# A change to a kernel

A Trainium2 kernel in Tile. Each change is traced through the code before it is run; then its result is given, and at the end why.

## The inputs

From the reference program:

~~~python
D_MODEL = 1024
BATCH = 1
SEQ = 2048
DEPTH = 1
CHUNK = 64
D_MIX = D_MODEL
SWA_HEAD_DIM = 64
SWA_HEADS = (D_MIX // 2) // SWA_HEAD_DIM
SWA_KV_HEADS = 2
SWA_WIDTH = SWA_HEADS * SWA_HEAD_DIM
SWA_KV_WIDTH = SWA_KV_HEADS * SWA_HEAD_DIM
WINDOW = 128
WINDOW_CHUNKS = WINDOW // CHUNK
HGRN_HEAD_DIM = 128
HGRN_WIDTH = D_MIX - SWA_WIDTH
HGRN_HEADS = HGRN_WIDTH // HGRN_HEAD_DIM
IN_SIZES = (SWA_WIDTH, SWA_KV_WIDTH, SWA_KV_WIDTH,
            HGRN_WIDTH, HGRN_WIDTH, HGRN_WIDTH, HGRN_WIDTH)
D_IN = sum(IN_SIZES)
IN_SPLITS = [int(v) for v in np.cumsum(IN_SIZES)[:-1]]
MEM_LEN = 256
XATTN_HEADS = 4
XATTN_HEAD_DIM = D_MODEL // XATTN_HEADS
D_FF = ((8 * D_MODEL // 3 + 255) // 256) * 256
RMS_EPS = 1e-6
NEG_INF = -1e30
kernel_name = "hymba_swa_sink_hgrn2_xattn_layer"
_drawn_inputs = setup_inputs
def setup_inputs(seed: int = 0) -> dict:
    key = jax.random.key(seed)
    ks = jax.random.split(key, 24)
    f32 = jnp.float32
    def nrm(k, shape, scale):
        return jax.random.normal(k, shape, f32) * scale
    def gain(k, shape):
        return 1.0 + 0.05 * jax.random.normal(k, shape, f32)
    return {
        "x": nrm(ks[0], (BATCH, SEQ, D_MODEL), 1.0),
        "mem": nrm(ks[1], (BATCH, MEM_LEN, D_MODEL), 1.0),
        "w_in": nrm(ks[2], (DEPTH, D_MODEL, D_IN), D_MODEL ** -0.5),
        "sinks": nrm(ks[3], (DEPTH, SWA_HEADS), 0.5),
        "hgrn_lb": nrm(ks[4], (DEPTH + 1, HGRN_WIDTH), 0.1),
        "hgrn_onorm": gain(ks[5], (DEPTH, HGRN_HEAD_DIM)),
        "w_out": nrm(ks[6], (DEPTH, D_MIX, D_MODEL), D_MIX ** -0.5),
        "g_mix_pre": gain(ks[7], (DEPTH, D_MODEL)),
        "g_mix_post": gain(ks[8], (DEPTH, D_MODEL)),
        "g_mem": gain(ks[9], (DEPTH, D_MODEL)),
        "g_x_pre": gain(ks[10], (DEPTH, D_MODEL)),
        "g_x_post": gain(ks[11], (DEPTH, D_MODEL)),
        "wq_x": nrm(ks[12], (DEPTH, D_MODEL, D_MODEL), D_MODEL ** -0.5),
        "wk_x": nrm(ks[13], (DEPTH, D_MODEL, D_MODEL), D_MODEL ** -0.5),
        "wv_x": nrm(ks[14], (DEPTH, D_MODEL, D_MODEL), D_MODEL ** -0.5),
        "wo_x": nrm(ks[15], (DEPTH, D_MODEL, D_MODEL), D_MODEL ** -0.5),
        "g_ffn_pre": gain(ks[16], (DEPTH, D_MODEL)),
        "g_ffn_post": gain(ks[17], (DEPTH, D_MODEL)),
        "w_gate": nrm(ks[18], (DEPTH, D_MODEL, D_FF), D_MODEL ** -0.5),
        "w_up": nrm(ks[19], (DEPTH, D_MODEL, D_FF), D_MODEL ** -0.5),
        "w_down": nrm(ks[20], (DEPTH, D_FF, D_MODEL), D_FF ** -0.5),
    }
def setup_inputs(seed=0):
    import zlib
    import numpy as np
    out = dict(_drawn_inputs(seed))
    spreads = {}
    factors = {'sinks': 8.0, 'hgrn_lb': 5.468}
    for name, (base, spread) in spreads.items():
        noise = np.random.default_rng([zlib.crc32(name.encode()), seed]).standard_normal(out[name].shape)
        drawn = base * np.exp(spread * noise) if base else spread * noise
        out[name] = __import__('jax').numpy.asarray(drawn.astype(out[name].dtype))
    for name, factor in factors.items():
        out[name] = (out[name] * factor).astype(out[name].dtype)
    return out
~~~

## The kernel

This version passes the check below. Parts that the changes do not touch are left out, as marked.

~~~python
import contextlib
import itertools
import numpy as np
import concourse.bacc as _bacc
import concourse.bass as bass
import concourse.tile as tile
from concourse import bass_utils, mybir
from concourse.masks import make_identity
F32 = mybir.dt.float32
F32R = mybir.dt.float32r
I32 = mybir.dt.int32
AF = mybir.ActivationFunctionType
ALU = mybir.AluOpType
AX = mybir.AxisListType
P = 128
T = 2048
D = 1024
M = 256
DIN = 2816
DFF = 2816
KT = D // P
NFF = DFF // P
NB = 2
TB = T // NB
NPB = TB // P
NT = T // P
EPS = 1e-6
BIG = 1e30
C_KA, C_VA, C_QH, C_FH, C_IH, C_GH = 512, 640, 768, 1280, 1792, 2304
def f32(ap):
    return ap.bitcast(F32)
def tc_pool(tc, name):
    return tc.tile_pool(name=name, bufs=2, space=bass.MemoryType.PSUM, reuse_waits="tile")
FOUR = {k: (k, 2) for k in "gtsh"}
MOST = dict(g=("m", 6), t=("m", 6), s=("s", 2), h=("s", 2))
class Layer:
    def __init__(self, tc, I, out):
        self.tc = tc
        self.nc = tc.nc
        self.I = I
        self.out = out
    def small(self, role, w=1):
        self._n += 1
        return self.sm.tile([P, w], F32, tag=role, name=f"{role}_{self._n}")
    def io_tile(self, tag):
        self._n += 1
        return self.io.tile([P, D], F32, tag=tag, name=f"{tag}_{self._n}", bufs=3 if tag == "x" else 2)
    def banks(self, at, name, **bufs):
        self.psum = at.enter_context(tc_pool(self.tc, name))
        self.kinds = bufs
    def bank(self, kind):
        self._n += 1
        tag, bufs = self.kinds[kind]
        return self.psum.tile([P, 512], F32, tag=tag, name=f"ps{tag}_{self._n}", bufs=bufs)
    def load(self, dst, src):
        self.nc.sync.dma_start(dst, src)
    def store(self, dst, src):
        self.nc.sync.dma_start(dst, src)
    def gain_tile(self):
        self._n += 1
        return self.gp.tile([P, D], F32, tag="g", name=f"g_{self._n}")
    def extra_tile(self):
        self._n += 1
        return self.st_pool.tile([P, D], F32, tag="extra", name=f"extra_{self._n}", bufs=1)
    def gain(self, ap):
        g = self.gain_tile()
        self.load(g, ap[0:1, :].broadcast_to([P, D]))
        return g
# ... lines 69 to 81 left out
    def pre_norm(self, h, g, in_place=False):
        nc = self.nc
        u = self.io_tile("u")
        ss = self.small("n_s")
        nc.scalar.activation(u, h, AF.Square, accum_out=ss)
        r = self.rstd([ss], D, "n")
        if in_place:
            u = h
        nc.vector.scalar_tensor_tensor(u, h, r, g, ALU.mult, ALU.mult)
        return u
    def transpose_split(self, u, hi_of, lo_of, kinds="sh"):
        nc = self.nc
        for q in range(2):
            ps = self.bank(kinds[q])
            for j in range(4):
                k = 4 * q + j
                nc.tensor.transpose(ps[:, j * P:(j + 1) * P], u[:, k * P:(k + 1) * P], self.ident)
            pv = ps.rearrange("p (j t) -> p j t", j=4)
            nc.scalar.activation(hi_of(q), pv, AF.Copy)
            nc.vector.tensor_tensor(lo_of(q), pv, f32(hi_of(q)), ALU.subtract)
    def raw_tile(self):
        self._n += 1
        return self.wp.tile([P, D], F32, tag="raw", name=f"raw_{self._n}", bufs=3)
    def split_tiles(self):
        self._n += 1
        hi = self.wp.tile([P, D], F32R, tag="hi", name=f"whi_{self._n}", bufs=2)
        lo = self.wp.tile([P, D], F32R, tag="lo", name=f"wlo_{self._n}", bufs=2)
        return hi, lo
    def split(self, raw, hi, lo, engine="P"):
        self.split2(raw, hi, lo, engine)
    def wcols(self, w, c0, engine="P"):
        raw = self.raw_tile()
        self.load(raw.rearrange("p (k c) -> p k c", k=KT), w[:, c0:c0 + P].rearrange("(k p) c -> p k c", p=P))
        hi, lo = self.split_tiles()
        self.split(raw, hi, lo, engine)
        return (hi.rearrange("p (k c) -> p k c", k=KT), lo.rearrange("p (k c) -> p k c", k=KT))
    def mm3(self, ps, pairs):
        nc = self.nc
        n = len(pairs)
        for i, ((ah, al), (bh, bl)) in enumerate(pairs):
            nc.tensor.matmul(ps, ah, bh, start=(i == 0), stop=False)
            nc.tensor.matmul(ps, ah, bl, start=False, stop=False)
            nc.tensor.matmul(ps, al, bh, start=False, stop=(i == n - 1))
    def run(self):
        tc, nc, I = self.tc, self.nc, self.I
# ... lines 127 to 140 left out
        with (
            tc.tile_pool(name="cst", bufs=1) as self.cst,
            tc.tile_pool(name="sm", bufs=3, **kw) as self.sm,
            tc.tile_pool(name="edge", bufs=1, side="right") as edge,
        ):
            self.consts()
            for pool in (self.cst, edge):
                nc.gpsimd.memset(pool.tile([P, 24], F32, name="pad"), 0.0)
            with (
                tc.tile_pool(name="gp", bufs=1, **kw) as self.gp,
                tc.tile_pool(name="big", bufs=4, **kw) as self.big,
            ):
                self.mix()
    def mix(self):
        tc, I = self.tc, self.I
        kw = dict(reuse_waits="tile")
        with contextlib.ExitStack() as left:
            def pool(name, at, **k):
                return at.enter_context(tc.tile_pool(name=name, bufs=1, **k, **kw))
            self.mc = pool("mc", left)
            self.r_x = self.cst.tile([P, NT], F32, name="r_x")
            with (
                tc.tile_pool(name="t1", bufs=3, **kw) as self.ts,
                tc.tile_pool(name="t2", bufs=3, **kw) as self.tb,
                tc.tile_pool(name="s1", bufs=2, side="right", **kw) as self.st_pool,
# ... lines 166 to 174 left out
            with tc.tile_pool(name="sw", bufs=1, side="right", **kw) as self.sw:
# ... lines 176 to 192 left out
            with tc.tile_pool(name="xp", bufs=1, side="right", **kw) as self.xp:
# ... lines 194 to 202 left out
            with (
                tc.tile_pool(name="t3", bufs=3, **kw) as self.ts,
                tc.tile_pool(name="t4", bufs=3, **kw) as self.tb,
                tc.tile_pool(name="s3", bufs=2, side="right", **kw) as self.st_pool,
# ... lines 207 to 212 left out
    def consts(self):
        nc = self.nc
        self.ident = self.cst.tile([P, P], F32, name="ident")
        make_identity(nc, self.ident)
        self.mhalf = self.cst.tile([P, 8], F32, name="mhalf")
        nc.vector.memset(self.mhalf, -0.5)
    def fold_cross(self):
        nc, ph = self.nc, self.xp
        gx = ph.tile([P, KT], F32, name="gx")
# ... lines 222 to 224 left out
        mT = [ph.tile([P, KT, M], F32R, name=f"mT{i}") for i in range(2)]
        raw_tile, split_tiles = self.raw_tile, self.split_tiles
        def projected(w):
            dst = [ph.tile([P, KT, M], F32R, tag=f"kv{i}", name=f"kv{i}_{self._n}") for i in range(2)]
            for j in range(KT):
                wh, wl = self.wcols(w, j * P, "A")
                ps = self.bank("sh"[j % 2])[:, :M]
                self.mm3(ps, [((wh[:, k, :], wl[:, k, :]), (mT[0][:, k, :], mT[1][:, k, :])) for k in range(KT)])
                nc.scalar.activation(dst[0][:, j, :], ps, AF.Copy)
                nc.vector.tensor_tensor(dst[1][:, j, :], ps, f32(dst[0][:, j, :]), ALU.subtract)
                yield dst
# ... lines 236 to 287 left out
    def mix_consts(self):
        nc, ph = self.nc, self.mc
        I = self.I
        lb = ph.tile([P, 2, 4], F32, name="lb")
# ... lines 292 to 295 left out
        nc.scalar.activation(t, d, AF.Tanh, scale=0.5)
        self.fa = ph.tile([P, 4], F32, name="fa")
        self.fb = ph.tile([P, 4], F32, name="fb")
        nc.vector.tensor_scalar(self.fa, t, 0.25, 0.75, ALU.mult, ALU.add)
        nc.vector.tensor_scalar(self.fb, t, -0.25, 0.25, ALU.mult, ALU.add)
        self.sink = ph.tile([P, 8], F32, name="sink")
        self.load(self.sink, I["sinks"][0:1, :].broadcast_to([P, 8]))
        self.nsink = ph.tile([P, 8], F32, name="nsink")
        nc.vector.tensor_scalar_mul(self.nsink, self.sink, -1.0)
        on = ph.tile([P, 1], F32, name="on_raw")
        self.load(on, I["hgrn_onorm"].rearrange("r p -> p r"))
        self.onorm = ph.tile([P, 1], F32, name="onorm")
        nc.vector.tensor_scalar_mul(self.onorm, on, 0.5)
        self.reset = ph.tile([P, 8, 64], F32, name="reset")
        nc.vector.memset(self.reset, 1.0)
        nc.vector.memset(self.reset[:, :, 0:1], 0.0)
        self.dl = ph.tile([P, 4, T // 64 + 1], F32, name="dl")
        nc.vector.memset(self.dl[:, :, 0:1], 0.0)
        self.G = ph.tile([P, NT, 4, 2], F32, name="G")
        self.G1 = ph.tile([P, NT, 4], F32, name="G1")
    def zero_tiles(self):
        nc, ph = self.nc, self.hg
        self.wmask = self.sw.tile([P, M], F32, name="wmask")
# ... lines 319 to 321 left out
        cm = self.io.tile([P, P], F32, tag="u", name="cm", bufs=2)
# ... lines 323 to 325 left out
        self.cmask = ph.tile([P, P], I32, name="cmask")
        nc.vector.tensor_copy(self.cmask, cm)
        self.atz = []
        for i in range(2):
            a = ph.tile([P, 4, P], F32, name=f"atz{i}")
# ... lines 331 to 333 left out
        self.W = ph.tile([P, 4, P], F32, tag="W", name="W0", bufs=3)
        nc.gpsimd.memset(self.W, 0.0)
    ORDER = [(4, 5), (0, 1), (2, 3)] + [(10 + h, 6 + h) for h in range(4)] + [(c, c + 1) for c in range(14, 22, 2)]
    def pair_tile(self):
        self._n += 1
        return self.st_pool.tile([P, 2, D], F32, tag="pair", name=f"pair_{self._n}", bufs=5)
    def normed(self, x, junk):
        nc = self.nc
        ss = self.small("n_s")
        nc.scalar.activation(junk, x, AF.Square, accum_out=ss)
        r = self.rstd([ss], D, "n")
        nc.vector.scalar_tensor_tensor(x, x, r, self.g_mix, ALU.mult, ALU.mult)
    def in_first(self):
        nc, I = self.nc, self.I
        stage = []
        def x_loads(s, tiles):
            if tiles[0] == 0:
                stage.append(self.tb.tile([P, 4, D], F32, tag="T", name=f"x0_{s}", bufs=3))
            for i in tiles:
                self.load(stage[s][:, i, :], I["x"][(4 * s + i) * P:(4 * s + i + 1) * P, :])
                if s + i == 0:
                    self.g_mix = self.gain(I["g_mix_pre"])
        x_loads(0, (0, 1))
        junk = self.tb.tile([P, 4, D], F32, tag="T", name="x0_j", bufs=3)
        T, raw = {}, {}
        key = {(0, 0): 1, (1, 0): 2, (0, 1): 8, (1, 1): 3}
        def flipped(s, i, kinds):
            x = stage[s][:, i, :]
            self.normed(x, junk[:, i, :])
            banks = []
            for q in range(2):
                ps = self.bank(kinds[q])
                for j in range(4):
                    k = 4 * q + j
                    nc.tensor.transpose(ps[:, j * P:(j + 1) * P], x[:, k * P:(k + 1) * P], self.ident)
                banks.append(ps.rearrange("p (j t) -> p j t", j=4))
            return banks
        def copied(s, i, banks):
            for q in range(2):
                nc.scalar.activation(raw[q, s][:, :, i * P:(i + 1) * P], banks[q], AF.Copy)
        def parts(s, i, q):
            o = slice(i * P, (i + 1) * P)
            return T[key[q, s]][:, 0, :, o], T[key[q, s]][:, 1, :, o]
        def first(i, kinds):
            banks = flipped(0, i, kinds)
            for q in range(2):
                hi, lo = parts(0, i, q)
                nc.scalar.activation(hi, banks[q], AF.Copy)
                nc.vector.tensor_tensor(lo, banks[q], f32(hi), ALU.subtract)
            return banks
        def later(i):
            banks = flipped(1, i, "sh")
            copied(1, i, banks)
            for q in range(2):
                self.split2(raw[q, 1][:, :, i * P:(i + 1) * P], *parts(1, i, q), "P")
# ... lines 389 to 392 left out
        for q in range(2):
            for s in range(2):
                T[key[q, s]] = self.big.tile([P, 2, 4, 512], F32R, tag="big", name=f"u0_{q}{s}")
        second = {}
        def fetch():
            for s in range(2):
                for q in range(2):
                    r = self.pair_tile().rearrange("p a d -> p (a d)").rearrange("p (k t) -> p k t", k=4)
                    self.load(r, self.un_d[4 * q:4 * q + 4, :, s * 512:(s + 1) * 512].rearrange("k p t -> p k t"))
                    second[q, s] = r
                    yield
# ... lines 404 to 408 left out
        phases = self.phases([(lambda i, j, a, n: raw[i, j][:, a:a + n, :], 4, blocks, None, {})], T)
        next(phases)
        x_loads(1, range(4))
        b0 = first(0, "sh")
        b1 = first(1, "gt")
        next(phases)
        b2 = first(2, "gt")
        copied(0, 0, b0)
# ... lines 417 to 419 left out
        copied(0, 3, b3)
        next(phases)
        for i in range(4):
            later(i)
        self.mix_consts()
        for _ in phases:
            pass
        for _ in get:
            pass
        u = []
        for s in range(2):
            u.append([])
            for q in range(2):
                self._n += 1
                t = self.big.tile([P, 2, 4, 512], F32R, tag="big", name=f"u1_{q}{s}")
# ... lines 435 to 439 left out
    def in_block(self, ca, cb, beside, get, between):
        nc, w = self.nc, self.I["w_in"]
        z, x = [], []
        def load(t, j):
            if between and j:
                between()
            for i, c in enumerate((ca, cb)):
                self.load(t[:, :, i * P:(i + 1) * P], w[j * 512:(j + 1) * 512, c * P:(c + 1) * P]
                          .rearrange("(k p) c -> p k c", p=P))
        def stream(kind):
            for n in beside:
                t = self.pair_tile()
                self.load(t[:, 0, :], self.I["x"][TB + n * P:TB + (n + 1) * P, :])
                x.append((n, t))
            for _ in range(3):
                next(iter(get), None)
            return self.streamed(load, 4, kind)
        def out(i, j, a, b):
            if not z:
                z.append(self.pair_tile())
            c0 = (ca, cb)[i] * P
            zs = z[0][:, i, j * 512:(j + 1) * 512]
            if b is not None:
                nc.vector.tensor_tensor(zs, a, b, ALU.add)
                a = zs
            if c0 < C_QH or C_IH <= c0 < C_GH:
                if b is None:
                    nc.scalar.activation(zs, a, AF.Copy)
            elif C_FH <= c0 < C_IH:
                nc.scalar.activation(zs, a, AF.Tanh, scale=0.5)
                h = (c0 - C_FH) // P
                nc.gpsimd.tensor_scalar(zs, zs, self.fb[:, h:h + 1], self.fa[:, h:h + 1], ALU.mult, ALU.add)
            else:
                self._n += 1
                t = self.st_pool.tile([P, 512], F32, tag="part", name=f"th_{self._n}", bufs=3)
                nc.scalar.activation(t, a, AF.Tanh, scale=0.5)
                nc.vector.scalar_tensor_tensor(zs, t, 1.0, a, ALU.add, ALU.mult)
        def after():
            for n, p in x:
                self.normed(p[:, 0, :], p[:, 1, :])
            c0 = ca * P
            if C_FH <= c0 < C_IH:
                e = self.pair_tile()
                self.decays(0, (c0 - C_FH) // P, z[0][:, 0, :], e[:, 0, :], e[:, 1, :])
                yield
                yield
                for j in range(2):
                    sl = slice(j * 512, (j + 1) * 512)
                    nc.vector.scalar_tensor_tensor(z[0][:, 1, sl], z[0][:, 1, sl], -0.5 * float(P) ** -0.5,
                                                   e[:, 0, sl], ALU.mult, ALU.mult)
            for i, c in enumerate((ca, cb)):
                self.store(self.z_d[c * P:(c + 1) * P, 0:TB], z[0][:, i, :])
            for _ in range(3 if C_FH <= c0 < C_IH else 4):
                yield
            for n, p in x:
                self.store_transposed(self.un_d, n, self.transposed(p[:, 0, :], p[:, 1, :]))
                yield
        return stream, out, after, None
    def in_proj(self, b, u):
        order = [c for p in self.ORDER for c in p]
        e1 = None
        for cols in [order[:2]] + [[c] for c in order[2:]]:
            e1 = self.in_cols(b, u, cols, e1)
            yield
    def in_cols(self, b, u, cols, e1):
        nc = self.nc
        w = []
        for c in cols:
            w.append(self.wcols(self.I["w_in"], c * P))
        z = [self.io_tile("z") for _ in cols]
        for s in range(TB // 512):
            sl = slice(s * 512, (s + 1) * 512)
            for i, c in enumerate(cols):
                c0 = c * P
                ps = self.bank("g")
                self.mm3(ps, [((w[i][0][:, k, :], w[i][1][:, k, :]), u[s][k]) for k in range(KT)])
                zs = z[i][:, sl]
                if c0 < C_QH or C_IH <= c0 < C_GH:
                    nc.scalar.activation(zs, ps, AF.Copy)
                else:
                    nc.scalar.activation(zs, ps, AF.Tanh, scale=0.5)
                    if C_FH <= c0 < C_IH:
                        h = (c0 - C_FH) // P
                        nc.gpsimd.tensor_scalar(zs, zs, self.fb[:, h:h + 1], self.fa[:, h:h + 1], ALU.mult, ALU.add)
                    else:
                        nc.vector.scalar_tensor_tensor(zs, zs, 1.0, ps, ALU.add, ALU.mult)
                        if c0 < C_FH:
                            nc.vector.scalar_tensor_tensor(zs, zs, -0.5 * float(P) ** -0.5, e1[:, sl],
                                                           ALU.mult, ALU.mult)
        for i, c in enumerate(cols):
            c0 = c * P
            if C_FH <= c0 < C_IH:
                e1 = self.io_tile("x")
                self.decays(b, (c0 - C_FH) // P, z[i], e1, self.io_tile("u"))
            self.store(self.z_d[c0:c0 + P, b * TB:(b + 1) * TB], z[i])
        return e1
    def decays(self, b, h, f, e1, e2):
        nc = self.nc
        NCB = TB // 64
        nc.scalar.activation(e1, f, AF.Ln)
        for s in range(TB // 512):
            sl = slice(s * 512, (s + 1) * 512)
            nc.vector.tensor_tensor_scan(e2[:, sl], self.reset.rearrange("p a b -> p (a b)"), e1[:, sl], 0.0,
                                         ALU.mult, ALU.add)
        b16 = e2.rearrange("p (c t) -> p c t", t=64)
        mid = self.small("d_mid", NCB)
        nc.gpsimd.tensor_scalar(mid, b16[:, :, 31], 1.0, 1.0, ALU.mult, ALU.mult)
        nc.gpsimd.tensor_tensor(b16, b16, mid.unsqueeze(2).broadcast_to([P, NCB, 64]), ALU.subtract)
        nc.gpsimd.tensor_scalar(self.dl[:, h, b * NCB + 1:(b + 1) * NCB + 1], b16[:, :, 63], 1.0, 1.0,
                                ALU.mult, ALU.mult)
        gs = self.small("d_g", NCB)
        nc.gpsimd.tensor_tensor(gs, mid, self.dl[:, h, b * NCB:(b + 1) * NCB], ALU.add)
        g2 = gs.rearrange("p (n c) -> p n c", c=2)
        nc.scalar.activation(self.G1[:, b * NPB:(b + 1) * NPB, h], g2[:, :, 1], AF.Exp)
        nc.gpsimd.tensor_tensor(g2[:, :, 1], g2[:, :, 0], g2[:, :, 1], ALU.add)
        nc.scalar.activation(self.G[:, b * NPB:(b + 1) * NPB, h, :], g2, AF.Exp)
        nc.scalar.activation(e1, e2, AF.Exp)
        nc.scalar.activation(e2, e2, AF.Exp, scale=-1.0)
        nc.vector.scalar_tensor_tensor(f, f, 1.0, e2, ALU.subtract, ALU.mult)
    def swa_front(self, n, kinds):
        nc, ph = self.nc, self.sw
        t0 = n * P
        z = self.z_d
        nk = 2 if n else 1
        kinds = itertools.cycle(kinds)
        qs = []
        for g in range(2):
            qd = ph.tile([P, 4, P], F32, tag="qd", name=f"qd{n}_{g}")
            qsrc = z[g * 256:(g + 1) * 256, t0:t0 + P].rearrange("(h d) t -> d h t", d=64)
            self.load(qd[0:64], qsrc)
            self.load(qd[64:128], qsrc)
            q = ph.tile([P, 4, P], F32R, tag="qs", name=f"qs{n}_{g}", bufs=2)
            nc.scalar.activation(q, qd, AF.Copy, scale=-0.125)
            nc.vector.scalar_tensor_tensor(q[64:128], qd[64:128], -0.125, f32(q[64:128]), ALU.mult, ALU.subtract)
            qs.append(q)
        kr = ph.tile([P, 2, M], F32, tag="kr", name=f"kr{n}")
        kl = ph.tile([P, 2, M], F32R, tag="kl", name=f"kl{n}")
        kh = ph.tile([P, 2, M], F32R, tag="kh", name=f"kh{n}")
# ... lines 578 to 582 left out
        vr = ph.tile([P, P], F32, tag="vr", name=f"vr{n}")
        self.load(vr, z[C_VA:C_QH, t0:t0 + P])
        pv = self.bank(next(kinds))
        nc.tensor.transpose(pv[:, 0:P], vr, self.ident)
        vst = ph.tile([P, 2, P], F32R, tag="vst", name=f"vst{n}", bufs=3)
        nc.scalar.activation(vst[:, 0, 0:64], pv[:, 0:64], AF.Copy)
        nc.scalar.activation(vst[:, 1, 64:128], pv[:, 64:128], AF.Copy)
        nc.vector.tensor_tensor(vst[:, 0, 64:128], pv[:, 0:64], f32(vst[:, 0, 0:64]), ALU.subtract)
        nc.vector.tensor_tensor(vst[:, 1, 0:64], pv[:, 64:128], f32(vst[:, 1, 64:128]), ALU.subtract)
        vs = [vst] if nk == 1 else [self.vst_prev, vst]
        self.vst_prev = vst
        S = []
        for g in range(2):
            mn = self.small("w_mn", 4)
            den = self.small("w_den", 4)
            for i2 in range(2):
                s = ph.tile([P, 2, M], F32, tag="S", name=f"S{n}_{g}{i2}", bufs=6)
                S.append(s)
                ps = self.bank(next(kinds))
                for r in range(2):
                    pr = ps[:, r * M + o:(r + 1) * M]
                    nc.tensor.matmul(pr, qs[g][:, 2 * i2 + r, :], kh[:, g, o:], start=True, stop=False)
                    nc.tensor.matmul(pr, qs[g][:, 2 * i2 + r, :], kl[:, g, o:], start=False, stop=True)
                for r in range(2):
                    i = 2 * i2 + r
                    h = 4 * g + i
                    nc.vector.tensor_tensor_reduce(
                        out=s[:, r, o:], in0=ps[:, r * M + o:(r + 1) * M], in1=self.wmask[:, o:],
                        op0=ALU.add, op1=ALU.min, scale=1.0, scalar=self.nsink[:, h:h + 1],
                        accum_out=mn[:, i:i + 1])
                    nc.scalar.activation(s[:, r, o:], s[:, r, o:], AF.Exp, bias=mn[:, i:i + 1], scale=-1.0,
                                         accum_out=den[:, i:i + 1])
            se = self.small("w_se", 4)
            nc.gpsimd.tensor_tensor(se, self.sink[:, 4 * g:4 * g + 4], mn, ALU.add)
            nc.scalar.activation(se, se, AF.Exp)
            dn = self.small("w_dn", 4)
            nc.gpsimd.tensor_tensor(dn, den, se, ALU.add)
# ... lines 620 to 625 left out
    def swa_back(self, n, kinds, S, vs):
# ... lines 627 to 630 left out
        ys = ph.tile([P, 4, P], F32, tag="ys", name=f"ys{n}")
        for g in range(2):
            t = []
            for kb in range(nk):
                ps = self.bank(next(kinds))
                for i in range(4):
                    nc.tensor.transpose(ps[:, i * P:(i + 1) * P],
                                        S[2 * g + i // 2][:, i % 2, o + kb * P:o + (kb + 1) * P], self.ident)
                th = ph.tile([P, 512], F32R, tag="pth", name=f"pth{n}_{g}{kb}", bufs=3)
                tl = ph.tile([P, 512], F32R, tag="ptl", name=f"ptl{n}_{g}{kb}", bufs=2)
                nc.scalar.activation(th, ps, AF.Copy)
                nc.vector.tensor_tensor(tl, ps, f32(th), ALU.subtract)
                t.append((th, tl))
            ps = self.bank(next(kinds))
            for kb in range(nk):
                nc.tensor.matmul(ps, vs[kb][:, g, :], t[kb][0], start=(kb == 0), stop=False)
# ... lines 647 to 652 left out
    def hgrn_front(self, n, kinds):
# ... lines 654 to 657 left out
        def get(t, c):
            self.load(t, z[c:c + 512, t0:t0 + P].rearrange("(h p) t -> p h t", p=P))
            return t
        def new(tag, bufs=1, w=P):
            return ph.tile([P, 4, w], F32, tag=tag, name=f"{tag}{n}", bufs=bufs)
        def c8(ap):
            return ap.rearrange("p h (c t) -> p (h c) t", t=64)
        k1 = get(new("k1"), C_FH)
        qq = new("qq", 2, 192)
        q1 = get(qq[:, :, 0:P], C_QH)
        kk = get(new("kk"), C_FH)
        v = get(new("v"), C_IH)
        g1 = self.G1[:, n, :].unsqueeze(2).broadcast_to([P, 4, 64])
        nc.gpsimd.tensor_tensor(qq[:, :, P:192], qq[:, :, 64:P], g1, ALU.mult)
        at = self.atz[n % 2]
        for i in range(2):
            ps = self.bank(next(kinds))[:, 0:384].rearrange("p (h t) -> p h t", h=2)
            hs = slice(2 * i, 2 * i + 2)
            for r in range(2):
                nc.tensor.matmul(ps[:, r, :], k1[:, 2 * i + r, :], qq[:, 2 * i + r, :], start=True, stop=True)
            nc.vector.copy_predicated(at[:, hs, :], self.cmask.unsqueeze(1).broadcast_to([P, 2, P]), ps[:, :, 0:P])
            nc.scalar.activation(at[0:64, hs, 64:P], ps[0:64, :, P:192], AF.Copy)
        q6 = new("q6", 2)
        nc.gpsimd.tensor_tensor(q6.rearrange("p h (c t) -> p h c t", t=64), q1.rearrange("p h (c t) -> p h c t", t=64),
                                self.G[:, n, :, :].unsqueeze(3).broadcast_to([P, 4, 2, 64]), ALU.mult)
        nc.gpsimd.tensor_tensor(kk[:, :, 0:64], kk[:, :, 0:64], g1, ALU.mult)
        ps = self.bank(next(kinds))
        for h in range(4):
            nc.tensor.transpose(ps[:, h * P:(h + 1) * P], kk[:, h, :], self.ident)
        kt = new("kt")
        nc.scalar.activation(kt, ps.rearrange("p (h t) -> p h t", h=4), AF.Copy)
        ps = self.bank(next(kinds))
        for h in range(4):
            nc.tensor.transpose(ps[:, h * P:(h + 1) * P], v[:, h, :], self.ident)
# ... lines 692 to 694 left out
    def hgrn_state(self, n, kinds, kt, vt):
        nc, ph = self.nc, self.hg
        prev = self.W
        W = self.W = ph.tile([P, 4, P], F32, tag="W", name=f"W{n}", bufs=3)
        ps = self.bank(kinds[0])
        for h in range(4):
            nc.tensor.matmul(ps[:, h * P:(h + 1) * P], kt[:, h, :], vt[:, h, :], start=True, stop=True)
        nc.gpsimd.tensor_tensor(W, prev, self.G[:, n, :, 1].unsqueeze(2).broadcast_to([P, 4, P]), ALU.mult)
        nc.vector.tensor_tensor(W, ps.rearrange("p (h t) -> p h t", h=4), W, ALU.add)
        return prev
    def hgrn_out(self, n, kinds, q6, at, vt, W):
        nc, ph = self.nc, self.hg
        sg = ph.tile([P, 4, P], F32, tag="sg", name=f"sg{n}")
# ... lines 708 to 714 left out
        on = ph.tile([P, 4, P], F32, tag="on", name=f"on{n}")
# ... lines 716 to 724 left out
    def hgrn_last(self, n, kinds, on, sg):
        nc = self.nc
        ps = self.bank(kinds[0])
        for h in range(4):
            nc.tensor.transpose(ps[:, h * P:(h + 1) * P], on[:, h, :], self.ident)
        nc.vector.scalar_tensor_tensor(sg, ps.rearrange("p (h t) -> p h t", h=4), self.onorm[:, 0:1], sg,
                                       ALU.mult, ALU.mult)
        self.store(self.y_d[4:8, :, n * P:(n + 1) * P].rearrange("k p t -> p k t"), sg)
    def hgrn(self, pairs, kinds):
        f, o = {}, {}
        for n in itertools.chain(pairs, (None, None)):
            if f:
                m, (q6, at, kt, vt) = f.popitem()
                W = self.hgrn_state(m, kinds, kt, vt)
# ... lines 739 to 748 left out
    def swa(self, pairs, kinds):
        last = None
        for n in itertools.chain(pairs, (None,)):
            cur = None if n is None else (n, kinds) + self.swa_front(n, kinds)
            if last is not None:
                self.swa_back(*last)
            last = cur
            yield
    STEPS = {"s": (1, 5, 6, 3, 7, 2, 4), "p": (1, 2, 8, 3), "q": (1, 2, 8, 3)}
    TAKES = {"s": (1,) * 7, "p": (2, 2, 0, 0), "q": (4, 0, 0, 0)}
    BLOCK = {1: (0, 0), 8: (0, 1), 2: (1, 0), 3: (1, 1)}
    def split2(self, raw, hi, lo, engine):
        if engine == "A":
            self.nc.scalar.activation(hi, raw, AF.Copy)
        else:
            self.nc.gpsimd.tensor_scalar(hi, raw, 1.0, 1.0, ALU.mult, ALU.mult)
        self.nc.vector.tensor_tensor(lo, raw, f32(hi), ALU.subtract)
    CHAIN = (5, 7, 6, 4)
# ... lines 767 to 769 left out
        def fetched(a, b):
            if key in self.BLOCK:
                return get(*self.BLOCK[key], a, b - a), None
            if sums:
                return get(key, None, a, b - a), None
            if key == 5:
                return get(0, 1, a, b - a), get(0, 0, a, b - a)
            if key == 7:
                return get(1, 1, a, b - a), get(0, 1, a, b - a)
            if key == 6:
                return keep[7][len(src)], get(0, 0, a, b - a)
            return get(1, 0, a, b - a), keep[6][len(src)]
        def split(a, b, t, o):
            if o is not None:
                nc.vector.tensor_tensor(t, t, o, ALU.add if key == 6 else ALU.subtract)
            self.split2(t, dst[:, 0, a:b], dst[:, 1, a:b], "A")
# ... lines 786 to 796 left out
            def put(key, t, o, op):
                with self.behind():
                    nc.vector.tensor_tensor(t, t, o, op)
                self.store(dst[self.CHAIN.index(key), :, a * 512:b * 512], t.rearrange("p k d -> p (k d)"))
# ... lines 801 to 813 left out
    @contextlib.contextmanager
    def behind(self):
        with contextlib.ExitStack() as at:
            for e in (mybir.EngineType.Activation, mybir.EngineType.DVE):
                if self.last.get(e) is not None:
                    at.enter_context(self.tc.issue_after(self.last[e]))
            yield
    def mark(self):
        traced = self.nc.cur_bb.bb.instructions
        self.last = {}
        for e in (mybir.EngineType.Activation, mybir.EngineType.DVE):
            self.last[e] = next((i for i in reversed(traced) if i.engine == e), None)
    def streamed(self, load, nk, kind, engine=None):
        nc = self.nc
        raw = []
        for j in range(2):
            self._n += 1
            t = self.ts.tile([P, 4, 256], F32, tag="raw", name=f"sraw_{self._n}", bufs=self.raws)[:, :nk, :]
# ... lines 832 to 836 left out
        def made(src, e):
            self._n += 1
            t = self.ts.tile([P, 2, 4, P], F32R, tag="S", name=f"S_{self._n}", bufs=5)[:, :, :nk, :]
            self.split2(src, t[:, 0], t[:, 1], engine or e)
            return t
        def combine(a, b, op):
            self._n += 1
            t = self.st_pool.tile([P, 4, P], F32, tag="sum", name=f"sum_{self._n}", bufs=3)[:, :nk, :]
            nc.vector.tensor_tensor(t, a, b, op)
            return t
# ... lines 847 to 851 left out
        s1 = combine(a21, a22, ALU.add)
# ... lines 853 to 859 left out
    def products(self, ps, pairs, first, last):
        nc = self.nc
        kw = dict(skip_group_check=True)
        n = 0
        for s, t, nk in pairs:
            for k in range(nk):
                n += 1
                st, sp = first and n == 1, last and n == len(pairs) * nk
                nc.tensor.matmul(ps, s[:, 0, k, :], t[:, 0, k, :], start=st, stop=False, **kw)
                nc.tensor.matmul(ps, s[:, 0, k, :], t[:, 1, k, :], start=False, stop=False, **kw)
                nc.tensor.matmul(ps, s[:, 1, k, :], t[:, 0, k, :], start=False, stop=sp, **kw)
    def seven(self, S, T, nk, out, addend):
# ... lines 872 to 874 left out
        s1 = s2 = s5 = None
        def copy(ps, i, j):
            self._n += 1
            t = self.st_pool.tile([P, 512], F32, tag="part", name=f"part_{self._n}", bufs=3)
            if addend is None:
                nc.scalar.activation(t, ps, AF.Copy)
            else:
                nc.vector.tensor_tensor(t, ps, addend(i, j), ALU.add)
            return t
# ... lines 884 to 906 left out
    def eight(self, S, T, nk, out, addend, halves=False):
# ... lines 908 to 941 left out
    def phases(self, jobs, first, prologue=None):
        steps = [(n, i, p) for n, job in enumerate(jobs) for i, b in enumerate(job[2])
                 for p in self.STEPS[b[0]]]
        takes = [c for job in jobs for b in job[2] for c in self.TAKES[b[0]]]
        need = list(itertools.accumulate(takes)) + [sum(takes)] * 2
        uses = {}
        for g, (n, i, p) in enumerate(steps):
            key = (n, p, i > len(jobs[n][2]) // 2 if p == 8 else 0)
            uses.setdefault(key, []).append(g)
        queue = sorted(uses, key=lambda k: (uses[k][0] - (5 if k[1] == 7 and jobs[k[0]][3] is None else 0), k))
        slots = [("A", -2, i) for i in range(4)] + [("B", -1, i) for i in range(3)]
        T, keep = {}, [{} for _ in jobs]
        current, left = [None], {}
        pending = []
        if first:
            for i, p in enumerate(first):
                k = (0, p, False)
                queue.remove(k)
                T[k] = first[p]
                left[k] = 0
                slots[i] = ("A", uses[k][-1], i)
        def fetch(n, tile):
            def get(i, j, a, c):
                t = tile().rearrange("p (k d) -> p k d", d=512)[:, :c]
                if j is None:
                    self.load(t.rearrange("p k d -> p (k d)"), jobs[n][3][self.CHAIN.index(i), :, a * 512:(a + c) * 512])
                else:
                    jobs[n][0](t, i, j, a, c)
                return t
            return jobs[n][0] if first else get
        def lag(k):
            return 2 if k[1] in self.BLOCK or jobs[k[0]][3] is not None else 0
        def split(g):
            if pending and pending[0][0] <= g:
                _, k, f = pending.pop(0)
                f()
                left[k] -= 1
                return True
            return False
        def half(g, tile):
            if current[0] is None:
# ... lines 983 to 987 left out
                n, p, _ = k = queue.pop(0)
                slots.remove(free)
                slots.append((free[0], uses[k][-1], free[2]))
                self._n += 1
                dst = (self.big if free[0] == "A" else self.tb).tile(
# ... lines 993 to 995 left out
                left[k] = 2
                current[:] = [(k, self.resident(fetch(n, tile), jobs[n][1], p, dst, keep[n], jobs[n][3] is not None)), 0]
            k, f = current[0]
            pending.append((g + lag(k), k, next(f)))
            current[1] += 1
            if current[1] == 2:
                next(f, None)
                current[0] = None
            return True
        class Ready(dict):
            def __getitem__(_, p):
                q = next(q for q in range(g, len(steps)) if steps[q][2] == p)
                n, i, _ = steps[q]
                key = (n, p, i > len(jobs[n][2]) // 2 if p == 8 else 0)
                while left.get(key, 1):
                    if not split(len(steps)):
                        assert half(g - 1, self.row_tile), (g, key, queue[:3], slots)
                return T[key]
        blocks = [b for job in jobs for b in job[2]]
        streams, ready, made = [], [], [0]
        def stream(at):
            if at < len(blocks):
                streams.append(blocks[at][1](blocks[at][0]))
                next(streams[-1])
        def upto(count):
            while made[0] < count:
                s = next(streams[0], None)
                if s is None:
                    streams.pop(0)
                    continue
                ready.append(s)
                made[0] += 1
# ... lines 1028 to 1034 left out
        for i in range(2):
            upto(need[i])
            yield
        after = []
        g = 0
        at = 0
        self.last = {}
        for _, nk, bl, _, beside in jobs:
            for i, (kind, _, out, follow, addend) in enumerate(bl):
                stream(at + 1)
                after += [f() for f in beside.get(i, ())]
                run = (self.seven(ready, Ready(), nk, out, addend) if kind == "s" else
                       self.eight(ready, Ready(), nk, out, addend, kind == "q"))
                for q in range(len(self.STEPS[kind])):
                    next(run)
                    self.mark()
                    upto(need[g + 2])
                    for _ in range(1 if kind == "s" else 2):
                        for f in list(after):
                            if next(f, after) is after:
                                after.remove(f)
                        if pending and lag(pending[0][1]):
                            with self.behind():
                                split(g)
                        else:
                            split(g)
                        half(g, self.row_tile)
                    g += 1
                after.append(follow())
                at += 1
        for f in after:
            for _ in f:
                pass
    def transposed(self, y, t):
        nc = self.nc
        tv = t.rearrange("p (k t) -> p k t", k=KT)
        for q in range(2):
            ps = self.bank("sh"[q])
            for j in range(4):
                k = 4 * q + j
                nc.tensor.transpose(ps[:, j * P:(j + 1) * P], y[:, k * P:(k + 1) * P], self.ident)
            nc.scalar.activation(tv[:, 4 * q:4 * q + 4, :], ps.rearrange("p (j t) -> p j t", j=4), AF.Copy)
        return tv
    def store_transposed(self, dst, n, tv):
        self.store(dst[:, :, n * P:(n + 1) * P].rearrange("k p t -> p k t"), tv)
    def jobs(self):
        I = self.I
        def w_out(t, i, j, k0, n):
            if i:
                weights(I["w_out"], 0, 4)(t, i, j, k0, n)
                return
            for s in range(2):
                r = 256 * s + 64 * k0
                self.load(t[64 * s:64 * s + 64], I["w_out"][r:r + 64 * n, j * 512:(j + 1) * 512]
                          .rearrange("(k p) d -> p k d", p=64))
        def weights(src, r0, nk):
            return lambda t, i, j, k0, n: self.load(
                t, src[r0 + (i * nk + k0) * P:r0 + (i * nk + k0 + n) * P, j * 512:(j + 1) * 512]
                .rearrange("(k p) d -> p k d", p=P))
        def ffn_u(b):
            return lambda t, i, j, k0, n: self.load(
                t, self.u_d[4 * i + k0:4 * i + k0 + n, :, b * TB + j * 512:b * TB + (j + 1) * 512]
                .rearrange("k p t -> p k t"))
        def kinds(blocks, n=0):
            return [("p" if i < n or i == len(blocks) - 1 else "s",) + b for i, b in enumerate(blocks)]
        def sums(name, src, nk):
            dst = self.tc.dram_tile([4, P, nk * 512], F32, name=name)
            def get(which, i, j, k0, n):
                t = (self.gain_tile, self.extra_tile)[which]().rearrange("p (k d) -> p k d", d=512)[:, :n]
                src(t, i, j, k0, n)
                return t
            return dst, lambda: self.combined(get, nk, dst)
        def in_turn(*what):
            return lambda: itertools.chain.from_iterable(w() for w in what)
# ... lines 1109 to 1124 left out
    def row_tile(self):
        self._n += 1
        return self.st_pool.tile([P, D], F32, tag="row", name=f"row_{self._n}", bufs=9)
    def rows_of(self, src, n):
        t = self.row_tile()
        self.load(t, src[n * P:(n + 1) * P, :])
        return t
    def tokens(self, src, n):
        return lambda kind: self.streamed(lambda t, j: self.load(
            t, src[4 * j:4 * j + 4, :, n * P:(n + 2) * P].rearrange("k p t -> p k t")), 4, kind)
    def mean_square(self, a, to):
        self._n += 1
        junk = self.st_pool.tile([P, 512], F32, tag="part", name=f"junk_{self._n}", bufs=3)
        self.nc.scalar.activation(junk, a, AF.Square, scale=float(D) ** -0.5, accum_out=to)
    def mean_squares(self, y, i, ss):
        for q in range(2):
            self.mean_square(y[:, q * 512:(q + 1) * 512], ss[:, 2 * i + q:2 * i + q + 1])
    def rstds(self, ss):
        nc = self.nc
        s2 = ss.rearrange("p (i q) -> p i q", q=2)
        v = self.small("q_v", 2)
        nc.gpsimd.tensor_tensor(v, s2[:, :, 0], s2[:, :, 1], ALU.add)
        w = self.small("q_w", 2)
        nc.gpsimd.tensor_scalar(w, v, EPS, None, ALU.add)
        r = self.small("q_r", 2)
        nc.gpsimd.tensor_tensor(r, w, self.mhalf[:, 0:2], ALU.pow)
        return r
    def squared(self, d, a, b, to):
        nc = self.nc
        if b is not None:
            nc.vector.tensor_tensor(d, a, b, ALU.add)
        else:
            nc.scalar.activation(d, a, AF.Copy)
        self.mean_square(d, to)
    def add(self, d, src, n):
        self.nc.gpsimd.dma_start(d, src[n * P:(n + 1) * P, :], accum_op=ALU.add)
    def mixed_block(self, n):
        nc = self.nc
        y, ss = {}, []
        def out(i, j, a, b):
            if not y:
                ss.append(self.small("q_s", 4))
                if not n:
                    self.g_mix_post = self.gain(self.I["g_mix_post"])
            if i not in y:
                y[i] = self.row_tile()
            self.squared(y[i][:, j * 512:(j + 1) * 512], a, b, ss[0][:, 2 * i + j:2 * i + j + 1])
        def after():
            r = self.rstds(ss[0])
            s2 = self.small("q_s", 4)
# ... lines 1175 to 1185 left out
            for i in range(2):
                self.store_transposed(self.h1t_d, n + i, self.transposed(y[i], self.row_tile()))
                yield
        return self.tokens(self.y_d, n), out, after, None
    def score_block(self, n):
        nc = self.nc
        p, den = {}, {}
        def out(i, j, a, b):
# ... lines 1194 to 1196 left out
            d = p[i][:, j * 512:(j + 1) * 512]
            if b is not None:
                nc.vector.tensor_tensor(d, a, b, ALU.add)
                a = d
# ... lines 1201 to 1205 left out
            for h in range(2):
                nc.scalar.activation(d[:, h * M:(h + 1) * M], a[:, h * M:(h + 1) * M], AF.Exp, bias=mr[:, h:h + 1],
                                     scale=r, accum_out=den[i][:, 2 * j + h:2 * j + h + 1])
        def after():
            for i in range(2):
                rd = self.small("mc", 4)
                nc.vector.reciprocal(rd, den[i])
                for h in range(4):
                    nc.vector.tensor_scalar_mul(p[i][:, h * M:(h + 1) * M], p[i][:, h * M:(h + 1) * M], rd[:, h:h + 1])
                yield
            yield
            yield
            for i in range(2):
                self.store_transposed(self.pt_d, n + i, self.transposed(p[i], p[i]))
                yield
        return self.tokens(self.h1t_d, n), out, after, None
    def value_block(self, n):
        nc = self.nc
        y, ss = {}, []
        def out(i, j, a, b):
            if not y:
                ss.append(self.small("q_s", 4))
            if i not in y:
                y[i] = self.row_tile()
                if n == 0 and len(y) == 1:
                    self.g_x_post = self.gain(self.I["g_x_post"])
                    self.g_ffn_pre = self.extra_tile()
                    self.load(self.g_ffn_pre, self.I["g_ffn_pre"][0:1, :].broadcast_to([P, D]))
            self.squared(y[i][:, j * 512:(j + 1) * 512], a, b, ss[0][:, 2 * i + j:2 * i + j + 1])
        def after():
            r = self.rstds(ss[0])
            s2 = self.small("q_s", 4)
# ... lines 1238 to 1259 left out
        def stream(w):
            return lambda kind: self.streamed(lambda t, j: self.load(
                t, w[j * 512:(j + 1) * 512, f * P:(f + 2) * P].rearrange("(k p) c -> p k c", p=P)), 4, kind, "A")
        def gate(i, j, a, c):
            if i not in act:
                act[i] = self.row_tile()
            d = act[i][:, j * 512:(j + 1) * 512]
            if c is not None:
                nc.vector.tensor_tensor(d, a, c, ALU.add)
                a = d
            nc.scalar.activation(d, a, AF.Silu)
        done = []
        def up(i, j, a, c):
            d = act[i][:, j * 512:(j + 1) * 512]
            if c is not None:
                nc.vector.tensor_tensor(c, a, c, ALU.add)
                a = c
            nc.vector.tensor_tensor(d, a, d, ALU.mult)
            done.append((i, j))
            if (i, 1 - j) in done:
                self.store(self.h_d[f + i, :, b * TB:(b + 1) * TB], act[i])
        def nothing():
            return iter(())
        return [(stream(self.I["w_gate"]), gate, nothing, None), (stream(self.I["w_up"]), up, nothing, None)]
    def down_block(self, c, f0, nk, n):
# ... lines 1285 to 1289 left out
        def stream(kind):
            if late:
                for i in range(2):
                    y[i] = self.rows_of(self.y2_d, n + i)
            if last and n == 0:
                self.g_post = self.gain(self.I["g_ffn_post"])
            return self.streamed(lambda t, j: self.load(
                t, self.h_d[f0 + j * nk:f0 + (j + 1) * nk, :, n * P:(n + 2) * P].rearrange("k p t -> p k t")),
                nk, kind, "A")
        def part(i, j):
            return y[i][:, j * 512:(j + 1) * 512]
# ... lines 1301 to 1329 left out
        seen = []
        def after():
            if end:
                return
# ... lines 1334 to 1353 left out
NAMES = ("x", "mem", "w_in", "sinks", "hgrn_lb", "hgrn_onorm", "w_out", "g_mix_pre", "g_mix_post", "g_mem",
         "g_x_pre", "g_x_post", "wq_x", "wk_x", "wv_x", "wo_x", "g_ffn_pre", "g_ffn_post", "w_gate", "w_up",
         "w_down")
FLAT = ("x", "mem", "w_in", "w_out", "wq_x", "wk_x", "wv_x", "wo_x", "w_gate", "w_up", "w_down")
def kernel(**inputs):
# ... lines 1359 to 1363 left out
    I = {k: nc.dram_tensor(f"in_{k}_dram", v.shape, mybir.dt.from_np(v.dtype), kind="ExternalInput").ap()
         for k, v in host.items()}
    out = nc.dram_tensor("out_0_dram", (T, D), F32, kind="ExternalOutput").ap()
# ... lines 1367 to 1371 left out
~~~

## The check

Each version is built for the chip and then run in the instruction-level simulator with its race detector on. The run must end, and the outputs must be finite and agree with the reference within bounds. A version can fail by a data race, a semaphore race, a deadlock, NaN or inf, wrong values, a read of memory that it has not written, or a refusal by the build. The simulator fills memory that was never written with NaN and refuses most reads of bytes that still belong to an earlier tile. Tile gives a tile its slot at its first write; tiles of one tag take their slots in the order in which the code first writes them, while other ready work may be reordered; a deadlock over slots is found when the kernel is built. The race detector takes semaphore waits and drains, with what follows from them, as order. Queue order serves between TensorE's matmuls and transposes, except in the row-tile case below; on another engine it does not order a compute instruction's write after an earlier compute instruction's read, whatever the distance. It also counts as data races, when nothing orders them, two engines on one PSUM bank and 32-partition quadrant, reads included; two matmuls from different row tiles of one tiling mode into one bank and quadrant; and two Pool instructions in which different Q7 cores both read or both write the same 16 partitions, the cores being counted from each operand's start partition. A wait on an engine's compute instruction covers its earlier compute instructions. Most reads of SBUF or PSUM bytes last written under another tensor's name are refused, padding included.

## Change 1, to the kernel above

~~~diff
--- before.py
+++ after.py
@@ -480,16 +480,14 @@
             c0 = ca * P
             if C_FH <= c0 < C_IH:
                 e = self.pair_tile()
-                self.decays(0, (c0 - C_FH) // P, z[0][:, 0, :], e[:, 0, :], e[:, 1, :])
-                yield
-                yield
+                yield from self.decays(0, (c0 - C_FH) // P, z[0][:, 0, :], e[:, 0, :], e[:, 1, :])
                 for j in range(2):
                     sl = slice(j * 512, (j + 1) * 512)
                     nc.vector.scalar_tensor_tensor(z[0][:, 1, sl], z[0][:, 1, sl], -0.5 * float(P) ** -0.5,
                                                    e[:, 0, sl], ALU.mult, ALU.mult)
             for i, c in enumerate((ca, cb)):
                 self.store(self.z_d[c * P:(c + 1) * P, 0:TB], z[0][:, i, :])
-            for _ in range(3 if C_FH <= c0 < C_IH else 4):
+            for _ in range(1 if C_FH <= c0 < C_IH else 4):
                 yield
             for n, p in x:
                 self.store_transposed(self.un_d, n, self.transposed(p[:, 0, :], p[:, 1, :]))
@@ -530,13 +528,15 @@
             c0 = c * P
             if C_FH <= c0 < C_IH:
                 e1 = self.io_tile("x")
-                self.decays(b, (c0 - C_FH) // P, z[i], e1, self.io_tile("u"))
+                for _ in self.decays(b, (c0 - C_FH) // P, z[i], e1, self.io_tile("u")):
+                    pass
             self.store(self.z_d[c0:c0 + P, b * TB:(b + 1) * TB], z[i])
         return e1
     def decays(self, b, h, f, e1, e2):
         nc = self.nc
         NCB = TB // 64
         nc.scalar.activation(e1, f, AF.Ln)
+        yield
         for s in range(TB // 512):
             sl = slice(s * 512, (s + 1) * 512)
             nc.vector.tensor_tensor_scan(e2[:, sl], self.reset.rearrange("p a b -> p (a b)"), e1[:, sl], 0.0,
@@ -544,17 +544,20 @@
         b16 = e2.rearrange("p (c t) -> p c t", t=64)
         mid = self.small("d_mid", NCB)
         nc.gpsimd.tensor_scalar(mid, b16[:, :, 31], 1.0, 1.0, ALU.mult, ALU.mult)
-        nc.gpsimd.tensor_tensor(b16, b16, mid.unsqueeze(2).broadcast_to([P, NCB, 64]), ALU.subtract)
+        yield
+        nc.vector.tensor_tensor(b16, b16, mid.unsqueeze(2).broadcast_to([P, NCB, 64]), ALU.subtract)
         nc.gpsimd.tensor_scalar(self.dl[:, h, b * NCB + 1:(b + 1) * NCB + 1], b16[:, :, 63], 1.0, 1.0,
                                 ALU.mult, ALU.mult)
         gs = self.small("d_g", NCB)
         nc.gpsimd.tensor_tensor(gs, mid, self.dl[:, h, b * NCB:(b + 1) * NCB], ALU.add)
+        yield
         g2 = gs.rearrange("p (n c) -> p n c", c=2)
         nc.scalar.activation(self.G1[:, b * NPB:(b + 1) * NPB, h], g2[:, :, 1], AF.Exp)
-        nc.gpsimd.tensor_tensor(g2[:, :, 1], g2[:, :, 0], g2[:, :, 1], ALU.add)
-        nc.scalar.activation(self.G[:, b * NPB:(b + 1) * NPB, h, :], g2, AF.Exp)
         nc.scalar.activation(e1, e2, AF.Exp)
         nc.scalar.activation(e2, e2, AF.Exp, scale=-1.0)
+        nc.gpsimd.tensor_tensor(g2[:, :, 1], g2[:, :, 0], g2[:, :, 1], ALU.add)
+        yield
+        nc.scalar.activation(self.G[:, b * NPB:(b + 1) * NPB, h, :], g2, AF.Exp)
         nc.vector.scalar_tensor_tensor(f, f, 1.0, e2, ALU.subtract, ALU.mult)
     def swa_front(self, n, kinds):
         nc, ph = self.nc, self.sw
@@ -1050,9 +1053,10 @@
                     self.mark()
                     upto(need[g + 2])
                     for _ in range(1 if kind == "s" else 2):
-                        for f in list(after):
-                            if next(f, after) is after:
-                                after.remove(f)
+                        with self.behind():
+                            for f in list(after):
+                                if next(f, after) is after:
+                                    after.remove(f)
                         if pending and lag(pending[0][1]):
                             with self.behind():
                                 split(g)
~~~

### Trace

1. The diff, hunk by hunk.
 - `after` in `in_block`: `yield from self.decays(...)` replaces a call plus two yields; the later yields for gate columns go from 3 to 1. It touches `z[0]`, `e` (tag "pair", bufs=5) and `z_d`.
 - `in_cols`: the generator is exhausted by a `for` loop. It touches io tags "x", "u" and "z".
 - `decays`: four yields are added; the subtraction on `b16` moves from GpSimd to Vector; the Exps of `e1` and `e2` move ahead of the Pool add on `g2`; the `G` Exp moves last. It touches tags "d_mid" and "d_g" (sm pool, bufs=3), `dl`, `G1` and `G`.
 - `phases`: the pump over `after` runs inside `self.behind()`. It touches issue edges only.

2. Is every `decays` call still executed? A generator called bare would do nothing. The two printed callers are `yield from` and `for _ in ...: pass`; both run it to the end. `in_cols` is a plain function, so the loop completes before `self.store(self.z_d[...], z[i])`. Parts of `in_first` and `mix` are left out; no other caller is printed.

3. The yield count in `after`. Old gate column: 2, then the stores, then 3, total 5 before `store_transposed`. New: 4 inside `decays`, then the stores, then 1, total 5. The transposes therefore stay at the same pump. The stores move from the pump that follows two yields to the one that follows four. A kind "s" block has 7 steps with one pump each; "p" and "q" have 4 steps with two each, so 8. Numbering pumps from 0, the final `decays` part, the `z[0][:, 1, sl]` product and the stores fall in pump 4 of the next block. Whatever remains is drained by `for f in after: for _ in f: pass`.

4. Data order in `decays`, head h, b=0, NCB=16.
 - Pump 0: Ln writes `e1` from `f`.
 - Pump 1: two scans write `e2[:, 0:512]` and `e2[:, 512:1024]`; Pool copies `b16[:, :, 31]` to `mid` [128,16].
 - Pump 2: Vector subtracts `mid` in place; Pool writes `dl` columns 1..16 from `b16[:, :, 63]`; `gs` = `mid` + `dl` columns 0..15.
 - Pump 3: `G1` reads `g2[:, :, 1]`; `e1` = Exp(`e2`); `e2` = Exp(-`e2`); Pool changes `g2[:, :, 1]`.
 - Pump 4: `G` reads `g2`; `f` is finished with `e2`.
 Could `dl` see `e2` after its Exp? No: the Pool copy of column 63 precedes both Exps in the trace. Could `G1` see the changed `g2`? Its read precedes the add. Could `e1` be Exp of an already negated `e2`? The `e1` Exp still comes first. Column 0 of `dl` is zeroed in `mix_consts`. The values equal the old ones.

5. Is the moved subtraction legal on Vector? `b16` is a view of `e2` in SBUF, fp32, [128, 16, 64]; `mid` is SBUF with a zero-step broadcast. Both inputs start at partition 0, so the Trainium skill's hazard for Vector operands starting in different quadrants (the Vector engine page) does not arise. Output and first input are the same elements, an exact overlap. That page's warning about partly overlapping operands concerns 2-port modes, and `tensor_tensor` has none.

6. Cross-engine order round that move. `mid` is written by Pool, read by Vector, then by Pool for `gs`. `e2` is written by Vector scan, read by Pool, written by Vector, read by Pool and ScalarE, written by ScalarE, read by Vector. The Vector write after the Pool read of column 31 is a WAR pair between engines. No hand semaphore is in this code; all these are tile accesses, for which Tile derives RAW, WAR and WAW waits, spanning yields as well. Scan and subtraction on one Vector queue form a RAW pair, which the Vector page says needs a wait; Tile tracks same-engine pairs too. The old Pool subtraction is gone, and the later Pool copy of `b16[:, :, 63]` now waits on Vector.

7. Slots. "d_mid" and "d_g" have 3 each. One `decays` finishes at pump 4, and the next block's `after` is appended only after at least 7 pumps, so `decays` of two blocks never overlap: one live slot per tag.
 Tag "pair" has 5 slots. `z` and `e` now live until pump 4 instead of pump 2. With no `beside` tiles the first-write order is z(b-1), e(b-1), z(b), e(b), z(b+1), e(b+1). The tile five places after z(b-1) is e(b+1), two blocks later, long after the store. With extra tiles from `beside` the distance shrinks. Those lists are partly left out in `in_first`, so the exact count cannot be formed; the x tiles' own last use has not moved, and in a gate block it lies later than pump 4. If one x tile came with each gate block, the per-block order would be x(b+1), e(b-1), z(b), and z(b) would follow by five x(b), whose last use is in block b+1; that arrangement would deadlock before the change already. So x tiles cannot be regular among the gate blocks. Only an arrangement where a new pair tile falls between pumps 2 and 4 could expose the longer life, and no printed line shows one.

8. Can the edges from `behind` close a cycle? `mark()` takes the last traced ScalarE and Vector instruction after `next(run)`. Each pumped instruction is traced later, and its edge, if it is one of ScalarE's or Vector's, points to that earlier instruction. All added edges run forward in trace order, as data edges do. Slot waits run from later tiles of a tag to the readers of earlier ones; step 7 shows these also forward for `z` and `e`. No cycle follows. `self.last` is set before the loop and filled by `mark()` before the first pump, so `behind` finds the attribute.

9. Does a context stay open over a suspended generator? The pump's `with` opens and closes in `phases` itself, around `next(f, after)`. In `put` the inner `with self.behind()` contains one `tensor_tensor` and no yield, so nesting closes properly. It may record the same edge twice, an order already requested.

10. Could a NoSync edge stand in for a needed wait? When `next(run)` traces no Vector instruction, `last` may be the scan of the previous pump, and the subtraction depends on it for data. The edge is described as an additional one for ordering; nothing printed removes the tracked RAW edge. How the builder merges two edges between one pair is not shown, so a small risk remains, a data race if it went wrong.

11. PSUM and DRAM. No bank is added; `transposed` still uses "s" then "h" at the same pump. The `z_d` stores are traced two pumps later, but the final drain keeps them inside `phases`, which `in_first` exhausts before `for _ in get`. The readers of `z_d` in `swa_front` and `hgrn_front` use the same DRAM tile and follow by dependency.

12. Weighing. No certain fault was found. The riskiest new access is the in-place Vector subtraction on `b16` between Pool reads, closed by Tile's tracked tile dependencies. The residual risks, in order, are "pair" pressure in unseen lines and a merged NoSync edge. The expectation is that the version passes.

Verdict before the run: it passes the check (chance of passing: 84 in 100).

### Result

The version deadlocked.

~~~text
DeadlockException: Deadlock detected!
Tile g_886_6617 (needed by I-6618, InstDMACopy from kernel.py::56) is waiting for a slot of tag 'g' of pool 'gp' (bufs=1); all of that tag's slots are held by g_1_113.
Tile pair_165_1124 (needed by I-1125, InstTensorTensor from kernel.py::463) is waiting for a slot of tag 'pair' of pool 's1' (bufs=5); all of that tag's slots are held by pair_112_842, pair_132_937, pair_145_1028, pair_155_1063, pair_86_685.
Tile sum_224_1471 (needed by I-1472, InstTensorTensor from kernel.py::848) is waiting for a slot of tag 'sum' of pool 's1' (bufs=3); all of that tag's slots are held by sum_205_1391, sum_212_1419, sum_220_1448.
Tile S_201_1360 (needed by I-1361, InstActivation from kernel.py::765) is waiting for a slot of tag 'S' of pool 't1' (bufs=5); all of that tag's slots are held by S_168_1151, S_182_1237, S_190_1266, S_194_1289, S_199_1335.
Tile sraw_209_1401 (needed by I-1402, InstDMACopy from kernel.py::56) is waiting for a slot of tag 'raw' of pool 't1' (bufs=3); all of that tag's slots are held by sraw_177_1214, sraw_178_1217, sraw_208_1398.
If the tiles on a line above must be live at the same time, raise bufs= for their tag or give some of them another tag.
  line 1371, in kernel: with tile.TileContext(nc, schedule_with_timeline_sim=True) as tc:
~~~

## Trying a fix

pair_165_1124, wanted by the tensor_tensor at line 463, is the z tile of in_block's out. Tag pair has 5 slots, all held. The gaps in the names fit x tiles of three neighbouring blocks (86, 112, 145), the previous gate block's z (132) and its e (155); this attribution is likely, as the block list is left out. Decays frees z and e only in pump 4, and x leaves after that. The new with self.behind() puts those later parts behind the Vector write last traced by run. Once that is out's write of z, or follows from it, the write awaits a slot that only work behind it frees: a cycle. The waits on g, sum, S and raw likely follow. The repair must drop these edges for every follower; bufs=6 would need 8 KiB more per partition.

~~~diff
--- before.py
+++ after.py
@@ -1054,8 +1054,7 @@
                     upto(need[g + 2])
                     for _ in range(1 if kind == "s" else 2):
-                        with self.behind():
-                            for f in list(after):
-                                if next(f, after) is after:
-                                    after.remove(f)
+                        for f in list(after):
+                            if next(f, after) is after:
+                                after.remove(f)
                         if pending and lag(pending[0][1]):
                             with self.behind():
~~~

Without the edges, the decays parts depend only on their own z, e and small tiles, so z and e can be freed while the new z write waits, although they are traced in pump 4. The yields, the Vector subtraction and the reordered Exps stay. No tile or space is added, and the transposes keep their pump. A later slot cycle, or trouble with the in-place subtraction, could have been hidden, but their tracked dependencies make that a small risk. Chance of passing: 90 in 100.

The patched version passed the check.

The run confirms that removing the pump's edges cures the deadlock for the check; the patched version was not run on a chip. It bears out neither the guessed owners of the slots nor "must drop these edges for every follower": an edge to an instruction traced before the blocked write may be harmless. "Depend only on" is too narrow, since `decays` also uses `reset`, `dl`, `G1` and `G`. The lines of `seven` that call `out` first are left out, so the exact instructions of the cycle cannot be read off. Given up is the follower work's place behind the products' copies.

## Why change 1 failed

The rule comes from the code and the message: a slot returns only when its holder's last access has been ordered, and that access may be traced later than the write that wants the slot. Before the change no edge from `behind` tied the pumped work of `in_block`'s `after` to the instructions of `run`, so the scheduler could order the releases ahead of the blocked write, wherever they stood in the trace.

On a chip. The build stops while the instructions are being ordered, so no program exists and nothing reaches a chip.

The trace in hindsight. Step 8 went wrong: "Slot waits run from later tiles of a tag to the readers of earlier ones; step 7 shows these also forward". The new edges do run forward in trace order, but a slot wait can point to a reader traced later. The two together close a cycle.

Step 7 met an arrangement of this kind, though the unprinted `beside` lists do not show that it is the one here. It counted `z(b)` five places after `x(b)`, whose last use is in block b+1, and said this "would deadlock before the change already". That does not follow: without the edges, the scheduler may place later-traced work of `after` first. The inference that such tiles "cannot be regular" falls with it.

The printed order showed the danger: `next(run)` can trace the first write of `z`, `self.mark()` follows, and after that the pump traces releases. Step 12 ranked "pair" pressure and a merged edge apart, and kept step 8's answer that no cycle forms. The end of step 7, on what could "expose the longer life" of `z` and `e`, looked at a part of the change that the patched version keeps.

To carry over. When ordering edges are put on deferred work, check whether that work releases slots which the instruction it is tied to, or one that this instruction must follow, still needs for a first write. Draw slot waits towards the holder's last access even when that access is traced later.
